# A change to a kernel

A Trainium2 kernel in raw Bass. Each change is traced through the code before it is run; then its result is given, and at the end why.

## The inputs

From the reference program:

~~~python
D_MODEL = 1024
BATCH = 1
SEQ = 2048
DEPTH = 1
HEAD_DIM = 64
N_HEADS = D_MODEL // HEAD_DIM
N_HEADS_A = N_HEADS // 2
N_KV_A = N_HEADS_A // 4
N_HEADS_B = N_HEADS - N_HEADS_A
N_KV_B = N_HEADS_B // 4
D_FF = 4 * D_MODEL
GRID_W = 64
BLOCK = 128
WINDOW = 128
N_BUCKETS = 32
MAX_DISTANCE = 128
ROPE_THETA = 10000.0
EPS = 1e-6
NEG_INF = -1e30
IN_WIDTHS = (N_HEADS_A * HEAD_DIM, N_KV_A * HEAD_DIM, N_KV_A * HEAD_DIM,
             N_HEADS_B * HEAD_DIM, N_KV_B * HEAD_DIM, N_KV_B * HEAD_DIM)
IN_TOTAL = sum(IN_WIDTHS)
kernel_name = "hybrid_axial_global_window_sink_encoder"
_drawn_inputs = setup_inputs
def setup_inputs(seed: int = 0) -> dict:
    key = jax.random.key(seed)
    ks = jax.random.split(key, 16)
    f32 = jnp.float32
    def gain(k, shape):
        return 1.0 + 0.02 * jax.random.normal(k, shape, f32)
    return {
        "x": jax.random.normal(ks[0], (BATCH, SEQ, D_MODEL), f32),
        "w_in": jax.random.normal(ks[1], (DEPTH, D_MODEL, IN_TOTAL), f32) * D_MODEL ** -0.5,
        "w_o": jax.random.normal(ks[2], (DEPTH, D_MODEL, D_MODEL), f32) * D_MODEL ** -0.5,
        "g_pre_mix": gain(ks[3], (DEPTH, D_MODEL)),
        "g_post_mix": gain(ks[4], (DEPTH, D_MODEL)),
        "q_norm_a": gain(ks[5], (DEPTH, HEAD_DIM)),
        "k_norm_a": gain(ks[6], (DEPTH, HEAD_DIM)),
        "sink_b": 0.5 * jax.random.normal(ks[7], (DEPTH, N_HEADS_B), f32),
        "rel_bias": 0.5 * jax.random.normal(ks[8], (N_BUCKETS, N_HEADS_B), f32),
        "g_pre_ffn": gain(ks[9], (DEPTH, D_MODEL)),
        "w_ffn_up": jax.random.normal(ks[10], (DEPTH, D_MODEL, D_FF), f32) * D_MODEL ** -0.5,
        "w_ffn_down": jax.random.normal(ks[11], (DEPTH, D_FF, D_MODEL), f32) * D_FF ** -0.5,
        "g_post_ffn": gain(ks[12], (DEPTH, D_MODEL)),
    }
def setup_inputs(seed=0):
    import zlib
    import numpy as np
    out = dict(_drawn_inputs(seed))
    spreads = {}
    factors = {'g_post_mix': 10.369,
     'q_norm_a': 8.0,
     'k_norm_a': 8.0,
     'sink_b': 64.0,
     'g_pre_ffn': 37.899,
     'g_post_ffn': 59.894}
    for name, (base, spread) in spreads.items():
        noise = np.random.default_rng([zlib.crc32(name.encode()), seed]).standard_normal(out[name].shape)
        drawn = base * np.exp(spread * noise) if base else spread * noise
        out[name] = __import__('jax').numpy.asarray(drawn.astype(out[name].dtype))
    for name, factor in factors.items():
        out[name] = (out[name] * factor).astype(out[name].dtype)
    return out
~~~

## The kernel

This version passes the check below. Parts that the changes do not touch are left out, as marked.

~~~python
from contextlib import ExitStack
import numpy as np
import concourse.bass as bass
from concourse import mybir
F32 = mybir.dt.float32
F32R = mybir.dt.float32r
ACT = mybir.ActivationFunctionType
ALU = mybir.AluOpType
AX = mybir.AxisListType.X
P = 128
D = 1024
SEQ = 2048
FF = 4 * D
HD = 64
HEADS = D // HD
NG = 2
GRP = 4
KT = D // P
NT = SEQ // P
IN_TOTAL = 1536
WINDOW = 128
SPAN = 3 * P
# ... lines 23 to 29 left out
QB = 512
NB = 512
FC = FF // P
CH = 512
NC = SEQ // CH
# ... lines 35 to 48 left out
def make_alloc(nc, ctx):
    def sb(name, shape, dt=F32):
        return ctx.enter_context(nc.sbuf_tensor(name, shape, dt))
    def ps(name, shape):
        return ctx.enter_context(nc.psum_tensor(name, shape, F32))
    def sem(name):
        return ctx.enter_context(nc.semaphore(name))
    return sb, ps, sem
# ... lines 57 to 60 left out
def project(nc, a, scratch):
    TURNED = 768 + P
    BLOCKS = 5
    with ExitStack() as ctx:
        sb, ps, sem = make_alloc(nc, ctx)
# ... lines 66 to 83 left out
        zero = rot[:, 0:NG]
# ... lines 85 to 97 left out
        v_out = flat[:, 20 * P:24 * P].rearrange("p (s g c) -> p s g c", s=2, g=NG)
# ... lines 99 to 101 left out
        def sem(name):
            scratch["early_sems"].append(ctx.enter_context(nc.semaphore(name)))
            return scratch["early_sems"][-1]
# ... lines 105 to 120 left out
        stored = [sem(f"stored{s}") for s in range(2)]
# ... lines 122 to 128 left out
        for g in range(NT // GRP):
            rows = [(4 * g + i, c) for i in range(GRP) for c in range(2)]
            blocks = [("block", BLOCKS * g + j) for j in range(BLOCKS)]
            uses += rows[0:6] + blocks + rows[6:] if g < NT // GRP - 1 else rows + blocks
        for i, use in enumerate(uses):
            bank_of[use] = i % 3
        def width(c):
            return slice(0, NB) if c == 0 else slice(NB, TURNED)
        def block_heads(j):
            return (scratch["q_t"], 8 + 2 * j, slice(HD, 2 * HD), slice(0, HD)) if j < 4 else (scratch["k_t"], NG, slice(0, HD), slice(HD, 2 * HD))
        block = ctx.enter_context(nc.Block())
        @block.sync
        def _(sp):
# ... lines 142 to 144 left out
            def load_w(k):
                if k >= 6:
                    sp.wait_ge(w_lo_made, k - 5)
                for to, of in ((slice(0, 768), slice(0, 768)), (slice(TURNED, IN_TOTAL), slice(768, 1408)), (slice(768, TURNED), slice(1408, IN_TOTAL))):
# ... lines 149 to 166 left out
            def store_turned(t):
# ... lines 168 to 170 left out
                sp.dma_start(k_cols[t][:, 0:NG], qk_t[:, s, 8:10]).then_inc(qk_stored[s], 16)
            def store_block(g, j):
                n = BLOCKS * g + j
                home, first, hi_rows, lo_rows = block_heads(j)
                cols = slice(g * NB, (g + 1) * NB)
                sp.wait_ge(local_lo_made, n + 1)
                for i in range(2):
                    half_rows = slice(i * HD, (i + 1) * HD)
# ... lines 179 to 194 left out
            for s in range(2):
                sp.wait_ge(qk_stored[s], 32 * (NT // 2))
                sp.wait_ge(stored[s], 16 * (NT // 2))
# ... lines 198 to 201 left out
        def _(act):
# ... lines 203 to 213 left out
            def evacuate(t, c):
                s = t % 2
                act.wait_ge(rows_done, 2 * t + c + 1)
                rows = pj[:, bank_of[t, c]]
                if c == 0:
                    at_least(act, head_var_made, t)
                    nc.scalar.activation(squares[:, 0:NB], rows, ACT.Square)
                    at_least(act, post_done, t - 1)
                    at_least(act, v_stored[s], 16 * (t // 2))
                else:
                    nc.scalar.activation(squares[:, NB:], rows[:, 0:P], ACT.Square)
                    at_least(act, stored[s], 16 * (t // 2))
                    nc.scalar.activation(v_out[:, s, :, 0:HD].bitcast(F32R), heads_view(rows[:, P:2 * P], NG), ACT.Copy)
                nc.scalar.activation(proj[:, s, width(c)], pj[:, bank_of[t, c], 0:width(c).stop - width(c).start], ACT.Copy).then_inc(evacuated, 1)
            def store_v(t):
                s = t % 2
                act.wait_ge(evacuated, 2 * t + 2)
                act.dma_start(scratch["v_win"][t + 1], heads_view(proj[:, s, 768:TURNED], NG)).then_inc(v_stored[s], 16)
            def store_global_v(t):
                s = t % 2
                act.wait_ge(v_made, t + 1)
                act.dma_start(scratch["v_glob"][t], v_out[:, s]).then_inc(stored[s], 16)
# ... lines 236 to 278 left out
        def _(pool):
# ... lines 280 to 296 left out
        def _(dve):
# ... lines 298 to 308 left out
            def xt_low(t):
                dve.wait_ge(xt_hi_made, t + 1)
                cols = slice(t % GRP * P, (t % GRP + 1) * P)
# ... lines 312 to 321 left out
            def head_roots(t):
# ... lines 323 to 328 left out
                nc.vector.tensor_tensor(v_out[:, s, :, HD:], heads_view(proj[:, s, 640:768], NG), v_out[:, s, :, 0:HD], ALU.subtract).then_inc(v_made, 1)
            def heads(t):
# ... lines 331 to 376 left out
            for t in range(NT):
# ... lines 378 to 381 left out
                heads(t)
# ... lines 383 to 391 left out
        def _(pe):
# ... lines 393 to 406 left out
            def step(t, c, k):
                cols = slice(t % GRP * P, (t % GRP + 1) * P)
# ... lines 409 to 417 left out
            def local_block(g, j):
# ... lines 419 to 421 left out
                cols = slice(TURNED + j * P, TURNED + (j + 1) * P)
# ... lines 423 to 467 left out
def local_queries(eng, scratch, tile, rows, n, landed):
    b, g = n // NG, n % NG
    heads = slice(8 + GRP * g, 8 + GRP * (g + 1))
    slot = tile[0:rows.stop - rows.start, n % 4]
    eng.dma_start(slot.bitcast(F32).rearrange("p (h c) -> p h c", h=GRP),
                  scratch["q_t"].rearrange("h p (t c) -> t p h c", c=P)[b][rows, heads]).then_inc(landed, 16)
def attend_global(nc, a, scratch):
    ITER = GRP * (SEQ // QB)
    TOTAL = NG * ITER
    UNITS = NT // 2
    HC = SEQ // QB
    QT = QB // P
    PAIRS = QT * SEQ // (2 * NB)
    LAG = 2
    SLOTS = 4
    QS = 4
    EARLY = 3
    BY_ADDS = UNITS - 1
    ADDS = BY_ADDS
    ONE_LOW, ONE_HIGH = HD, HD + 32
    with ExitStack() as ctx:
        sb, ps, _ = make_alloc(nc, ctx)
# ... lines 490 to 498 stand in the diff
        p_lo = sb("p_lo", [P, SLOTS, 2 * QB], F32R)
        p_sum = sb("p_sum", [P, 2, 2 * QB])
        part_max = sb("part_max", [P, 2, QT, PAIRS // QT])
        row_max = sb("row_max", [P, 2, QT], F32R)
        o_a = sb("o_a", [P, 2, QB])
        o_b = sb("o_b", [P, 2, QB])
        o_down = sb("o_down", [P, 2, QB])
        o_half = sb("o_half", [P, QB])
        o_sum = sb("o_sum", [P, 2, QB])
        ones_high = sb("g_ones_high", [P, 2 * HD])
        ones_low = sb("g_ones_low", [P, 2 * HD], F32R)
        table = sb("table", [N_BUCKETS + 1, 8])
        onehot = sb("onehot", [N_BUCKETS + 1, 512])
        bias_row = sb("bias_row_sb", [8, 512])
        wkt, wq_all, wq_one = scratch["wkt"], scratch["wq_all"], scratch["wq_one"]
        s_ps = ps("s_ps", [P, 4, NB])
        m_ps = ps("m_ps", [P, 2, NB])
        oa_ps = ps("oa_ps", [P, NB])
# ... lines 517 to 520 left out
        row_stored, row_spread = sem("g_row_stored"), sem("g_row_spread")
        local_filled, local_loaded = sem("g_local_filled"), sem("g_local_loaded")
        k_loaded = [[sem(f"g_k_loaded{g}{c}") for c in range(2)] for g in range(NG)]
        k_low_loaded = [sem(f"g_k_low_loaded{g}") for g in range(NG)]
        v_loaded = [sem(f"g_v_loaded{g}") for g in range(NG)]
        v_copied = sem("g_v_copied")
        q_loaded = [sem(f"g_q_loaded{s}") for s in range(QS)]
        max_product, max_reduced = sem("g_max_product"), sem("g_max_reduced")
        max_ready = sem("g_max_ready")
        max_placed = [sem(f"g_max_placed{s}") for s in range(2)]
        scores_ready, p_hi_ready, probs_ready = sem("g_scores_ready"), sem("g_p_hi_ready"), sem("g_probs_ready")
        p_lo_ready, added = sem("g_p_lo_ready"), sem("g_added")
        high_used, low_used, sum_used = sem("g_high_used"), sem("g_low_used"), sem("g_sum_used")
        oa_kept, ob_kept = sem("g_oa_kept"), sem("g_ob_kept")
        shifted = [sem(f"g_shifted{s}") for s in range(2)]
        summed = sem("g_summed")
        den_stored = [sem(f"g_den_stored{s}") for s in range(2)]
        o_stored = [sem(f"g_o_stored{s}") for s in range(2)]
        def pair_of(n, u):
# ... lines 540 to 545 stand in the diff
            eng.dma_start(kt[0:HD, g, 1].bitcast(F32), scratch["k_t"][g, HD:2 * HD]).then_inc(k_low_loaded[g], 16)
        def load_v(eng, g):
            eng.dma_start(v[:, :, g].bitcast(F32), scratch["v_glob"][:, :, g].rearrange("t p c -> p t c")).then_inc(v_loaded[g], 16)
        block = ctx.enter_context(nc.Block())
        @block.sync
        def _(sp):
            def load_q(n):
                at_least(sp, scores_ready, UNITS * (n - QS + 1))
                sp.dma_start(q_all[:, n % QS].bitcast(F32), q_chunks[n // HC, n % HC]).then_inc(q_loaded[n % QS], 16)
                sp.dma_start(q_max[0:HD, n % QS].bitcast(F32), q_chunks[n // HC, n % HC, HD:2 * HD]).then_inc(q_loaded[n % QS], 16)
            def load_k(g):
                for c in range(2):
                    cols = slice(c * 2 * NB, (c + 1) * 2 * NB)
                    for half in (slice(0, HD), slice(HD, 2 * HD)):
                        sp.dma_start(kt[half, g, 0, cols].bitcast(F32), scratch["k_t"][g, 0:HD, cols]).then_inc(k_loaded[g][c], 16)
            def place_max(n):
                sp.wait_ge(max_ready, n + 1)
                for t in range(QT):
                    row = q_max[HD:HD + 1, n % QS, t * P:(t + 1) * P].bitcast(F32)
# ... lines 565 to 578 left out
            def load_local_keys(c):
                cols = slice(P + c * SEQ // 4, P + (c + 1) * SEQ // 4)
                from_cols = slice(c * SEQ // 4, (c + 1) * SEQ // 4)
                keys = scratch["k_t"].rearrange("g p n -> p g n")[:, NG:, from_cols]
                for half in (slice(0, HD), slice(HD, 2 * HD)):
                    sp.dma_start(wkt[half, :, 0, cols].bitcast(F32), keys[0:HD]).then_inc(local_loaded, 16)
                sp.dma_start(wkt[0:HD, :, 1, cols].bitcast(F32), keys[HD:]).then_inc(local_loaded, 16)
            load_q(0)
            load_k(0)
            load_q(1)
            load_q(2)
            place_max(0)
            for n in range(TOTAL):
                if n % ITER == 1 and n // ITER + 1 < NG:
                    load_k(n // ITER + 1)
                if n % ITER == 2 and n // ITER + 1 < NG:
                    load_k_low(sp, n // ITER + 1)
                    load_v(sp, n // ITER + 1)
                if TOTAL - 16 <= n < TOTAL - 12:
                    load_local_keys(n - TOTAL + 16)
# ... lines 599 to 604 stand in the diff
                    load_q(n + 3)
                if n > 0:
                    shift(n - 1)
                if n + 1 < TOTAL:
                    place_max(n + 1)
                if n == 1:
                    sp.wait_ge(row_ready, 1)
                    sp.dma_start(scratch["bias_row"], bias_row[:]).then_inc(row_stored, 16)
                if 4 <= n < 12:
                    sp.wait_ge(row_stored, 16)
                    sp.dma_start(scratch["bias"][n - 4], scratch["bias_row"][n - 4:n - 3].to_broadcast([P, 512])).then_inc(row_spread, 16)
                if n > 0:
                    store(n - 1)
            shift(TOTAL - 1)
# ... lines 619 to 626 stand in the diff
                sp.wait_ge(den_stored[s], 32 * (TOTAL // 2))
        @block.gpsimd
        def _(pool):
            nc.gpsimd.memset(table[N_BUCKETS:N_BUCKETS + 1], 1.0).then_inc(filled, 1)
            nc.gpsimd.memset(kt[HD:HD + 1, :, 1, :].bitcast(F32), -1.0).then_inc(filled, 1)
            pool.drain()
            nc.gpsimd.memset(v_one[:, :, :, HD:ONE_HIGH].bitcast(F32), 1.0)
            pool.drain()
            nc.gpsimd.memset(v_one[:, :, :, ONE_HIGH:].bitcast(F32), 0.0).then_inc(filled, 1)
            pool.drain()
            nc.gpsimd.memset(ones_high[:, 0:ONE_HIGH], 0.0)
            pool.drain()
            nc.gpsimd.memset(ones_high[:, ONE_HIGH:], 1.0)
            nc.gpsimd.memset(ones_low[:].bitcast(F32), 0.0)
            pool.drain()
            nc.gpsimd.memset(ones_low[:, ONE_LOW:ONE_HIGH].bitcast(F32), 1.0).then_inc(filled, 1)
            pool.drain()
            nc.gpsimd.memset(wkt[HD:HD + 1, :, 1].bitcast(F32), 0.0)
            nc.gpsimd.memset(wq_one[HD:HD + 1].bitcast(F32), 1.0)
            pool.drain()
            for end in (0, SEQ + P):
# ... lines 648 to 660 left out
            for n in range(TOTAL):
                s = n % 2
                for u in range(1, BY_ADDS):
# ... lines 664 to 666 left out
                    pool.wait_ge(p_hi_ready, UNITS * n + u + 1)
                    first = p_hi[:, (UNITS * n) % SLOTS].bitcast(F32) if u == 1 else p_sum[:, s]
                    nc.gpsimd.tensor_tensor(p_sum[:, s], first, p_hi[:, (UNITS * n + u) % SLOTS].bitcast(F32), ALU.add).then_inc(added, 1)
# ... lines 670 to 675 left out
        def _(act):
            def keep_a(n):
                s = n % 2
                act.wait_ge(high_used, UNITS * (n + 1))
# ... lines 680 to 682 left out
            def keep_b(n):
                s = n % 2
                act.wait_ge(low_used, UNITS * (n + 1))
# ... lines 686 to 688 left out
            def exponentials(n, u):
                at = UNITS * n + u
                slot = at % SLOTS
                scored = s_ps[:, 2 * (u % 2):2 * (u % 2) + 2].rearrange("p b c -> p (b c)")
                act.wait_ge(scores_ready, at + 1)
                at_least(act, high_used, at - SLOTS + 1)
                before = at - SLOTS
                if at >= SLOTS and before % UNITS < BY_ADDS:
                    act.wait_ge(added, ADDS * (before // UNITS) + max(before % UNITS, 1))
                nc.scalar.activation(p_hi[:, slot], scored, ACT.Exp).then_inc(p_hi_ready, 1)
                nc.scalar.activation(scored, scored, ACT.Exp).then_inc(probs_ready, 1)
            def copy_v(g):
                act.wait_ge(v_loaded[g], 16)
                nc.scalar.activation(v_one[:, :, g, 0:HD], v[:, :, g, 0:HD].bitcast(F32), ACT.Copy).then_inc(v_copied, 1)
# ... lines 703 to 708 left out
            for n in range(TOTAL):
                for u in range(UNITS):
                    if u == 4 and n % ITER == ITER - 2 and n // ITER + 1 < NG:
                        copy_v(n // ITER + 1)
# ... lines 713 to 723 left out
        def _(dve):
# ... lines 725 to 733 left out
            def low(n, u):
                at = UNITS * n + u
# ... lines 736 to 747 left out
            for n in range(TOTAL):
                for u in range(UNITS):
                    if n > 0 or u > 0:
                        low(n if u else n - 1, (u - 1) % UNITS)
# ... lines 752 to 754 left out
            low(TOTAL - 1, UNITS - 1)
        @block.tensor
        def _(pe):
            def max_products(n, m):
# ... lines 759 to 761 left out
                pe.wait_ge(k_loaded[n // ITER][m % (PAIRS // QT)], 32)
# ... lines 763 to 768 left out
                for e in range(2):
                    last = nc.tensor.matmul(bank[:, e], q_all[:, n % QS, t * P:(t + 1) * P],
                                            kt[:, n // ITER, 0, (c + e) * NB:(c + e + 1) * NB], start=True, stop=True)
                last.then_inc(max_product, 1)
            def scores(n, u):
                at = UNITS * n + u
                g = n // ITER
# ... lines 776 to 782 left out
                for e in range(2):
                    keys = slice((2 * u + e) * P, (2 * u + e + 1) * P)
                    bank = s_ps[:, 2 * (u % 2) + e]
                    nc.tensor.matmul(bank, kt[:, g, 0, keys], q_all[:, n % QS], start=True, stop=False)
                    last = nc.tensor.matmul(bank, kt[0:HD + 1, g, 1, keys], q_max[0:HD + 1, n % QS], start=False, stop=True)
                last.then_inc(scores_ready, 1)
            def weigh(n, u):
                at = UNITS * n + u
                g = n // ITER
                slot = at % SLOTS
                pe.wait_ge(p_hi_ready, at + 1)
                if u == 0 and n % ITER == 0:
# ... lines 795 to 798 left out
                for e in range(2):
                    last = nc.tensor.matmul(oa_ps[:], v[:, 2 * u + e, g], p_hi[:, slot, e * QB:(e + 1) * QB],
                                            start=(u == 0 and e == 0), stop=(u == UNITS - 1 and e == 1))
# ... lines 802 to 807 left out
                for e in range(2):
                    last = nc.tensor.matmul(ob_ps[:], v_one[:, 2 * u + e, g], p_lo[:, slot, e * QB:(e + 1) * QB],
                                            start=(u == 0 and e == 0), stop=(u == UNITS - 1 and e == 1))
# ... lines 811 to 823 left out
            for n in range(TOTAL):
                for u in range(UNITS):
                    at = UNITS * n + u
# ... lines 827 to 830 left out
                    if at >= LAG:
                        weigh((at - LAG) // UNITS, (at - LAG) % UNITS)
                    if u == 4 and n > 0:
                        total(n - 1, False)
            for u in range(UNITS - LAG, UNITS):
                weigh(TOTAL - 1, u)
            pe.wait_ge(ob_kept, TOTAL)
            total(TOTAL - 1, True)
def sum_and_scale_loads(eng, scratch, t, s, landed):
    sums = scratch["o_t"].rearrange("(j e) p (t c) -> t e p j c", e=2, c=P)
    for e in range(2):
        eng.dma_start(scratch["sums"][e * HD:(e + 1) * HD, s], sums[t, e]).then_inc(landed, 16)
    for part in range(2):
        rows = scratch["rden"][part].rearrange("(j e) (t c) -> t e j c", e=2, c=P)
        eng.dma_start(scratch["rd"][part * HD:(part + 1) * HD:32, s].bitcast(F32), rows[t]).then_inc(landed, 16)
def attend_window(nc, a, scratch):
    TOTAL = NT * NG
    QS = 4
    SB = 3
    with ExitStack() as ctx:
        sb, ps, sem = make_alloc(nc, ctx)
# ... lines 852 to 858 stand in the diff
        minus_one = sb("w_minus_one", [P, GRP])
        row_max = sb("w_row_max", [P, 2, GRP])
        neg_max = sb("w_neg_max", [P, 2, GRP])
        sums = sb("w_sums", [P, 2, GRP])
        sink_gap = sb("w_sink_gap", [P, 2, GRP])
        sink_exp = sb("w_sink_exp", [P, 2, GRP])
        den = sb("w_g_den", [P, 2, P])
        den_sum = sb("w_g_den_sum", [P, P])
        rden_all = sb("w_g_rden", [P, P])
        rden_hi = sb("w_g_rden_hi", [P, P], F32R)
# ... lines 869 to 875 stand in the diff
        o = room[:, 2 * GRP * P:2 * GRP * (P + HD)].rearrange("p (s h c) -> p s h c", s=2, h=GRP)
        ta_ps = ps("w_ta", [P, GRP, P])
# ... lines 878 to 884 stand in the diff
        fold_made = sem("w_fold_made")
        den_loaded, den_inverted, rden_stored = sem("w_den_loaded"), sem("w_den_inverted"), sem("w_rden_stored")
        scores_done, biased, max_ready = sem("w_scores_done"), sem("w_biased"), sem("w_max_ready")
# ... lines 888 to 896 stand in the diff
        v_spans = [bass.AP(tensor=v_rows.tensor, offset=v_rows.offset + g * HD,
                           ap=[[P * NG * HD, NT], [NG * HD, P], [P * NG * HD, 3], [1, HD]]) for g in range(NG)]
        block = ctx.enter_context(nc.Block())
        @block.sync
        def _(sp):
            def load_q(n):
                at_least(sp, scores_done, GRP * (n - QS + 1))
                for tile, part in ((q_all, slice(0, 2 * HD)), (q_one, slice(HD, 2 * HD))):
                    local_queries(sp, scratch, tile, part, n, q_loaded[n % QS])
# ... lines 906 to 914 stand in the diff
                sp.dma_start(den[:, j], scratch["den"][j].rearrange("n (t q) -> (n t) q", q=P)).then_inc(den_loaded, 16)
            def store(n, b, g):
                sp.wait_ge(o_ready, n + 1)
                cols = slice(GRP * HD * g, GRP * HD * (g + 1))
                sp.dma_start(scratch["mix"][b][:, cols], o[:, g].rearrange("p h c -> p (h c)")).then_inc(stored[g], 16)
            def step(n, g, b):
                if n > 0 and n + 3 < TOTAL:
                    load_q(n + 3)
                if 0 < n < TOTAL - 1:
                    load_v(n + 1)
                if n == 6:
                    sp.wait_ge(den_inverted, 1)
                    for part, tile in enumerate((rden_hi, rden_lo)):
                        sp.dma_start(scratch["rden"][part].rearrange("h (t q) -> (h t) q", q=P), tile[:].bitcast(F32)).then_inc(rden_stored, 16)
                if 8 <= n < 8 + KT:
                    sp.dma_start(scratch["w_o_raw"][:, n - 8], w_o_tiles[n - 8]).then_inc(ahead_loaded, 16)
                if n == 18:
                    sp.wait_ge(rd_filled, 1)
                    sp.wait_ge(rden_stored, 32)
                    for t in range(2):
                        sum_and_scale_loads(sp, scratch, t, t, ahead_loaded)
                if not (isinstance(n, int) and n < 4):
                    store(n - 4, b - 2, g)
            every(sp, NT, step)
            for n in range(TOTAL - 4, TOTAL):
                store(n, n // NG, n % NG)
                if n == TOTAL - 3:
                    for g in range(NG):
# ... lines 943 to 950 stand in the diff
            nc.gpsimd.memset(one[:], 1.0)
            nc.gpsimd.memset(minus_one[:], -1.0)
            pool.drain()
            def gap(n, s):
                pool.wait_ge(max_ready, n + 1)
                at_least(pool, sink_ready, n - 1)
                nc.gpsimd.tensor_tensor(sink_gap[:, s], sink[:, GRP * s:GRP * (s + 1)], neg_max[:, s], ALU.add).then_inc(gap_ready, 1)
            def denominator(n, s):
                at_least(pool, rden_ready, n)
                pool.wait_ge(sink_ready, n + 1)
                nc.gpsimd.tensor_tensor(total[:], sums[:, s], sink_exp[:, s], ALU.add)
                pool.drain()
                at_least(pool, o_ready, n - 1)
                nc.gpsimd.tensor_tensor(rden[:, s], total[:], minus_one[:], ALU.pow).then_inc(rden_ready, 1)
            def split_v(n, s, b):
                pool.wait_ge(v_loaded[s], 16 * (b + 1))
                at_least(pool, weighed, n - 1)
                nc.gpsimd.tensor_tensor(v[:, s, :, 0:HD], v_in[:, s], spread(one[:].unsqueeze(2), [P, SPAN // P, HD]), ALU.mult)
                pool.drain()
# ... lines 970 to 990 left out
        def _(act):
            def exponentials(n, s):
                act.wait_ge(max_ready, n + 1)
                at_least(act, rden_ready, n - 1)
                for h in range(GRP):
                    nc.scalar.activation(probs[:, s, h], probs[:, s, h], ACT.Exp, bias=neg_max[:, s, h:h + 1],
# ... lines 997 to 1000 left out
                act.wait_ge(p_turned, n + 1)
                at_least(act, weighed, n - 1)
                nc.scalar.activation(pt_hi[:, s], pt_ps[:], ACT.Copy).then_inc(pt_hi_made, 1)
            def keep_o(n, s):
                act.wait_ge(weighed, n + 1)
                at_least(act, o_turned, n - 1)
                nc.scalar.activation(ot[:, s], o_ps[:], ACT.Copy).then_inc(ot_ready, 1)
            exponentials(0, 0)
            def step(n, s, b):
                if not (isinstance(n, int) and n < 2):
                    keep_o(n - 2, s)
                high(n, s)
                if not known(n, TOTAL - 1):
                    exponentials(n + 1, 1 - s)
            every(act, NT, step)
            keep_o(TOTAL - 2, 0)
            keep_o(TOTAL - 1, 1)
        @block.vector
# ... lines 1019 to 1026 stand in the diff
                    nc.vector.tensor_tensor_reduce(probs[:, s, h], s_ps[:, (GRP * n + h) % SB, 0:SPAN], bias[:, head], 1.0,
                                                   sink[:, head:head + 1], ALU.add, ALU.max, row_max[:, s, h:h + 1]).then_inc(biased, 1)
                dve.drain()
                nc.vector.tensor_scalar(neg_max[:, s], row_max[:, s], -1.0, None, ALU.mult).then_inc(max_ready, 1)
            def low(n, s):
                dve.wait_ge(pt_hi_made, n + 1)
                at_least(dve, weighed, n - 1)
                nc.vector.tensor_tensor(pt_lo[:, s], pt_ps[:], pt_hi[:, s].bitcast(F32), ALU.subtract).then_inc(pt_lo_made, 1)
            def finish(n, s, b):
                dve.wait_ge(o_turned, n + 1)
                dve.wait_ge(rden_ready, n + 1)
                at_least(dve, stored[s], 16 * b)
                nc.vector.tensor_tensor(o[:, s], ta_ps[:, :, 0:HD], spread(rden[:, s].unsqueeze(2), [P, GRP, HD]),
                                        ALU.mult).then_inc(o_ready, 1)
            def invert_denominators():
                dve.wait_ge(den_loaded, 32)
                nc.vector.tensor_tensor(den_sum[:], den[:, 0], den[:, 1], ALU.add)
                dve.drain()
                nc.vector.reciprocal(rden_all[:], den_sum[:])
# ... lines 1046 to 1063 left out
        def _(pe):
            def scores(n, s, b, h):
# ... lines 1066 to 1068 left out
                keys = bass.ds(b * P, SPAN)
                qs = slice(h * P, (h + 1) * P)
                nc.tensor.matmul(s_ps[:, (GRP * n + h) % SB, 0:SPAN], q_all[:, n % QS, qs], kt[:, s, 0, keys], start=True, stop=False)
                nc.tensor.matmul(s_ps[:, (GRP * n + h) % SB, 0:SPAN], q_one[0:HD + 1, n % QS, qs], kt[0:HD + 1, s, 1, keys], start=False, stop=True).then_inc(scores_done, 1)
# ... lines 1073 to 1117 left out
def mix_heads(nc, a, scratch):
    with ExitStack() as ctx:
        sb, ps, sem = make_alloc(nc, ctx)
        split_w = scratch["wide"][:].rearrange("p (c e k n) -> p c e k n", c=2, e=2, k=KT)
        w_hi, w_lo = split_w[:, :, 0], split_w[:, :, 1]
        w_raw, heads, sums, rd, pick = (scratch[name] for name in ("w_o_raw", "heads", "sums", "rd", "pick"))
# ... lines 1124 to 1161 left out
        t_hi = scratch["wide"][:].rearrange("p (o k n) -> p o k n", o=8, n=NB)
# ... lines 1163 to 1168 left out
        def _(sp):
            def load_x(t):
                at_least(sp, x1_made, t)
                sp.dma_start(x_in[:], x_tiles[t]).then_inc(x_loaded, 16)
            sp.dma_start(g_post[:], a["g_post_mix"].to_broadcast([P, D])).then_inc(const_in, 16)
            sp.dma_start(g_ffn[:], a["g_pre_ffn"].to_broadcast([P, D])).then_inc(const_in, 16)
            load_x(0)
            def store_x1(t, s):
                sp.wait_ge(x1_made, t + 1)
                sp.dma_start(scratch["x1"][t], x1[:, s]).then_inc(x1_stored[s], 16)
            def store_h(i):
                s = i % 2
                sp.wait_ge(t_made, i + 1)
                blocks = (h[:, s, 0, 0:KT // 2], t_out[:, 1], h[:, s, 0, KT // 2:], h[:, s, 1, 0:KT // 2], t_out[:, 0],
                          t_out[:, 2], h[:, s, 1, KT // 2:])
                for o in range(7) if i < NT // 2 - 1 else (1, 3, 4, 5):
                    to = t_first[:, i, o] if i < NT // 4 else t_tiles[i - NT // 4, o]
                    sp.dma_start(to, blocks[o]).then_inc(h_stored[s], 16)
            def tile(t, s, p):
                if t % 2 == 1 and t > 1:
# ... lines 1189 to 1194 stand in the diff
            every(sp, NT // 2, tile)
            store_h(NT // 2 - 1)
            sp.wait_ge(up_loaded, 16)
            for s in range(2):
                sp.wait_ge(x1_stored[s], 16 * (NT // 2))
                sp.wait_ge(h_stored[s], 112 * (NT // 4))
        @block.gpsimd
        def _(pool):
            for done in scratch["early_sems"]:
                pool.sem_clear(done)
            nc.gpsimd.memset(half[:], -0.5)
            pool.drain()
            def inverse_root(out, value, made, ready, t):
                pool.wait_ge(made, t + 1)
                nc.gpsimd.tensor_tensor(out, value, half[:], ALU.pow).then_inc(ready, 1)
            def tile(t, s, p):
                if not (isinstance(t, int) and t == 0):
                    inverse_root(rstd1[:, 1 - s:2 - s], var1[:, 1 - s:2 - s], var1_made, rstd1_ready, t - 1)
                at_least(pool, y_made, t - 1)
                inverse_root(rstd[:, s:s + 1], var[:, s:s + 1], var_made, rstd_ready, t)
            every(pool, NT // 2, tile)
            inverse_root(rstd1[:, 1:2], var1[:, 1:2], var1_made, rstd1_ready, NT - 1)
        @block.scalar
# ... lines 1218 to 1223 stand in the diff
            def heads_high(t, s):
                act.wait_ge(heads_turned, t + 1)
                at_least(act, proj_done, 2 * (t - 1))
                nc.scalar.activation(ht_hi[:, s, KT // 2:], ht[:], ACT.Copy)
                act.wait_ge(hn_made, t + 1)
                nc.scalar.activation(ht_hi[:, s, 0:KT // 2], sums[:, s], ACT.Copy).then_inc(ht_hi_made, 1)
            def keep_h(t):
                act.wait_ge(xn_turned, t + 1)
                at_least(act, h_stored[t // 2 % 2], 112 * (t // 4))
                nc.scalar.activation(h[:, t // 2 % 2, t % 2], xt[:], ACT.Copy).then_inc(h_kept, 1)
            def square(t, s, c):
                act.drain()
                at_least(act, var_made, t - 1)
                act.wait_ge(proj_done, 2 * t + c + 1)
                at_least(act, x1_stored[s], 16 * (t // 2))
                at_least(act, xn_made, t - 1)
                if t < 2:
                    act.wait_ge(w_lo_made, KT)
                nc.scalar.activation(x1[:, s, c * NB:(c + 1) * NB], pj[:, s, c], ACT.Square, accum_out=ss[:, s, c:c + 1]).then_inc(squared, 1)
# ... lines 1243 to 1282 left out
        def _(dve):
# ... lines 1284 to 1343 left out
        def _(pe):
# ... lines 1345 to 1349 left out
            def turn_heads(t, s, p):
                at_least(pe, heads_loaded[s], 16 * p)
                at_least(pe, ht_lo_made, t)
                for k in range(KT // 2):
                    last = nc.tensor.transpose(ht[:, k], heads[:, s, k * P:(k + 1) * P], ident[:])
# ... lines 1355 to 1396 left out
def ffn_up(nc, a, scratch, sem, pr):
    PAIRS = FC // 2
    GROUPS = 2
    TOTAL = GROUPS * PAIRS
# ... lines 1401 to 1405 left out
    with ExitStack() as ctx:
        sb, _, _ = make_alloc(nc, ctx)
        t_hi = scratch["wide"][:].rearrange("p (o k n) -> p o k n", o=8, n=NB)
# ... lines 1409 to 1648 left out
def ffn_down(nc, a, scratch, out, sem, pr, up):
    HK = FC // 2
    TILES = SEQ // (2 * P)
    P1, P2, P5, P6, P7, P3, P4 = range(7)
    TOTAL = 7 * HK
# ... lines 1654 to 1661 left out
    with ExitStack() as ctx:
        sb, _, _ = make_alloc(nc, ctx)
# ... lines 1664 to 1676 left out
        rows = sb("d_rows", [P, 2, TILES, 2, NB])
# ... lines 1678 to 1694 left out
        c11, c12, c21, c22 = (rows[:, c, :, h] for c in range(2) for h in range(2))
        UNITS = up["units"]
# ... lines 1697 to 1699 left out
        def parts(n):
            p, k = n // HK, 2 * (n % HK)
            even, odd = w_tiles[k], w_tiles[k + 1]
            return {P1: ((0, even[:, 0]),), P2: ((0, odd[:, 0]),), P5: ((slice(0, 2), even),), P6: ((0, odd[:, 1]),),
                    P7: ((0, odd[:, 1]), (1, even[:, 1])), P3: ((slice(0, 2), odd),), P4: ()}[p]
# ... lines 1705 to 1721 left out
        def load(sp, n):
            if n < SLOTS:
                sp.wait_ge(products, 7 * (UNITS - 1) + n + 1)
# ... lines 1725 to 1728 left out
            if n < HK:
                sp.wait_ge(up["s_stored"][n % 2], 48 * (UNITS // 2 if n >= HK - 2 else UNITS // 2 - 1))
            if n == HK:
                for s in range(2):
                    sp.wait_ge(up["s_stored"][s], 48 * (UNITS // 2))
            if n == P5 * HK:
                sp.wait_ge(up["a_sums_stored"], 64 * UNITS)
            sp.dma_start(s_lo[:, n % SLOTS].bitcast(F32), scratch["act"][n // HK, n % HK]).then_inc(s_loaded[n % SLOTS], 16)
        def high(act, n):
# ... lines 1738 to 1744 left out
            if n < SLOTS:
                act.wait_ge(products, 7 * (UNITS - 1) + 2 + n // 2)
# ... lines 1747 to 1756 left out
        def on_sync(sp):
# ... lines 1758 to 1760 left out
            def store(i):
                sp.wait_ge(out_made, i + 1)
                sp.dma_start(out_tiles[2 * (i % TILES) + i // TILES], rows[:, i // TILES, i % TILES]).then_inc(out_stored, 16)
            for n in range(1, TOTAL):
                if n + RAW < TOTAL:
                    load(sp, n + RAW)
                if n == SLOTS:
                    sp.wait_ge(products, 7 * UNITS)
# ... lines 1769 to 1780 left out
        def on_gpsimd(pool):
            pool.wait_ge(products, 7 * UNITS)
# ... lines 1783 to 1788 left out
        def on_scalar(act):
# ... lines 1790 to 1792 left out
            def square(c, t, h):
                act.drain()
                return nc.scalar.activation(junk[:], rows[:, c, t, h], ACT.Square, accum_out=ss[:, c, t, h:h + 1])
# ... lines 1796 to 1815 left out
        def on_vector(dve):
# ... lines 1817 to 1847 left out
            def finish(c, t, h, value):
# ... lines 1849 to 1851 left out
                return nc.vector.scalar_tensor_tensor(out=rows[:, c, t, h], in0=value, scalar=rstd[:, c, t:t + 1],
                                                      in1=x1[:, i % XS, h], op0=ALU.mult, op1=ALU.add)
            for n in range(TOTAL):
# ... lines 1855 to 1873 left out
                if n // HK == P4 and 1 <= t <= TILES:
                    nc.vector.drain()
                    finish(0, t - 1, slice(0, 2), rows[:, 0, t - 1]).then_inc(out_made, 1)
# ... lines 1877 to 1887 left out
        def on_tensor(pe):
            def tile(n, t):
                p, k, s = n // HK, n % HK, n % SLOTS
                if n == 0:
                    free = (("act_made", 4 * (UNITS - 1)), ("p1_kept", UNITS), ("u2_made", UNITS), ("u3_made", UNITS),
                            *(("act_made", 4 * (UNITS - 1) + c + 1) for c in range(4)))
# ... lines 1894 to 1899 left out
                cols = slice(t * P, (t + 1) * P)
# ... lines 1901 to 1921 left out
        def _(sp):
# ... lines 1923 to 1925 left out
        def _(pool):
# ... lines 1927 to 1929 left out
        def _(act):
# ... lines 1931 to 1933 left out
        def _(dve):
# ... lines 1935 to 1937 left out
        def _(pe):
            up["tensor"](pe, first)
            on_tensor(pe)
def build(nc, a, out, kind="Internal"):
    def dram(name, shape):
        return nc.dram_tensor(name, shape, F32, kind=kind).ap()
    scratch = {
        "early_sems": [],
        "q_t": dram("q_turned", [HEADS, P, SEQ]),
        "k_t": dram("k_turned", [2 * NG, P, SEQ]),
        "bias": dram("bias_rows", [8, P, 512]),
        "bias_row": dram("bias_row", [8, 512]),
        "v_glob": dram("v_glob", [NT, P, NG, 2 * HD]),
        "o_t": dram("o_turned", [HEADS // 2, HD, SEQ]),
        "den": dram("den", [2, HEADS // 2 * SEQ // QB, QB]),
        "rden": dram("rden", [2, HEADS // 2, SEQ]),
        "v_win": dram("v_win", [NT + 2, P, NG, HD]),
        "mix": dram("mix", [NT, P, HEADS // 2 * HD]),
        "x1": dram("x1", [NT, P, D]),
        "t": dram("h_blocks", [7, P, KT // 2, NB]),
# ... lines 1958 to 1964 stand in the diff
        with ExitStack() as through:
# ... lines 1966 to 1978 stand in the diff
                scratch["heads"] = sb("m_heads", [P, 2, D // 2])
                scratch["sums"] = sb("m_sums", [P, 2, KT // 2, P])
                scratch["rd"] = sb("m_rd", [P, 2, KT // 2, P], F32R)
                scratch["pick"] = sb("m_pick", [P, P], F32R)
                attend_window(nc, a, scratch)
                mix_heads(nc, a, scratch)
            _, ps, sem = make_alloc(nc, whole)
            pr = ps("f_pr", [P, 8, NB])
            up = ffn_up(nc, a, scratch, sem, pr)
        ffn_down(nc, a, scratch, out, sem, pr, up)
def host_constants():
    freqs = np.float32(ROPE_THETA) ** (-np.arange(16, dtype=np.float32) / np.float32(16))
    pos = np.arange(SEQ)
    ang = np.stack([(pos // GRID_W).astype(np.float32)[:, None] * freqs, (pos % GRID_W).astype(np.float32)[:, None] * freqs], 1)
    c, s = np.cos(ang).astype(np.float32), np.sin(ang).astype(np.float32)
    cos = np.stack([c, c], 2).reshape(SEQ, HD)
    sin = np.stack([-s, s], 2).reshape(SEQ, HD)
    rel = np.arange(512) - 255
# ... lines 1997 to 2014 left out
def kernel(**inputs):
# ... lines 2016 to 2019 left out
    out = nc.dram_tensor("out", (1, SEQ, D), F32, kind="ExternalOutput").ap()
# ... lines 2021 to 2023 left out
~~~

## The check

Each version is built for the chip and then run in the instruction-level simulator with its race detector on. The run must end, and the outputs must be finite and agree with the reference within bounds. A version can fail by a data race, a semaphore race, a deadlock, NaN or inf, wrong values, a read of memory that it has not written, or a refusal by the build. The simulator fills memory that was never written with NaN and refuses most reads of bytes that still belong to an earlier tile.

## Change 1, to the kernel above

~~~diff
--- before.py
+++ after.py
@@ -490,9 +490,10 @@
         def sem(name):
             scratch["early_sems"].append(ctx.enter_context(nc.semaphore(name)))
             return scratch["early_sems"][-1]
-        kt = sb("kt", [P, NG, 2, SEQ], F32R)
-        v = sb("v", [P, NT, NG, 2 * HD], F32R)
-        v_one = sb("v_one", [P, NT, NG, 2 * HD], F32R)
+        room, keys, values = scratch["wide"], NG * 2 * SEQ, NT * NG * 2 * HD
+        kt = room[:, 0:keys].rearrange("p (g e n) -> p g e n", g=NG, e=2)
+        v = room[:, keys:keys + values].rearrange("p (t g c) -> p t g c", t=NT, g=NG)
+        v_one = room[:, keys + values:keys + 2 * values].rearrange("p (t g c) -> p t g c", t=NT, g=NG)
         q_all = sb("q_all", [P, QS, QB], F32R)
         q_max = sb("q_max", [P, QS, QB], F32R)
         p_hi = sb("p_hi", [P, SLOTS, 2 * QB], F32R)
@@ -540,6 +541,9 @@
             return n + (2 if u >= UNITS - EARLY else 1), (u + EARLY) % UNITS
         def first_bank(m):
             return (m_ps, s_ps[:, 0:2], s_ps[:, 2:4])[m % 3][:, 0:2]
+        rows = scratch["bias"]
+        bias_tiles = bass.AP(tensor=rows.tensor, offset=rows.offset + P - 1, ap=[[511, P], [P * 512, 8], [1, SPAN]])
+        window_bias = kt[:, 0].rearrange("p e n -> p (e n)")[:, 0:8 * SPAN].rearrange("p (h n) -> p h n", h=8)
         q_chunks = scratch["q_t"].rearrange("h p (c q) -> h c p q", q=QB)
         o_chunks = scratch["o_t"].rearrange("h p (c q) -> h c p q", q=QB)
         def load_k_low(eng, g):
@@ -599,6 +603,10 @@
                 if TOTAL - 12 <= n < TOTAL - 8:
                     for tile, rows in ((wq_all, slice(0, 2 * HD)), (wq_one, slice(HD, 2 * HD))):
                         local_queries(sp, scratch, tile, rows, n - TOTAL + 12, local_loaded)
+                if n == TOTAL - 7:
+                    sp.wait_ge(row_spread, 16 * 8)
+                    sp.wait_ge(scores_ready, UNITS * ITER)
+                    sp.dma_start(window_bias.bitcast(F32), bias_tiles).then_inc(local_loaded, 16)
                 if n == TOTAL - 8:
                     sp.dma_start(scratch["sink"][:], a["sink_b"].to_broadcast([P, 8])).then_inc(local_loaded, 16)
                 if n + 3 < TOTAL:
@@ -619,8 +627,7 @@
             store(TOTAL - 1)
             sp.wait_ge(ob_kept, TOTAL + 1)
             sp.dma_start(scratch["den"][1, TOTAL - 1:TOTAL], o_b[ONE_HIGH:ONE_HIGH + 1, TOTAL % 2]).then_inc(den_stored[TOTAL % 2], 16)
-            sp.wait_ge(row_spread, 16 * 8)
-            sp.wait_ge(local_loaded, 16 * (4 * 3 + 4 * 2 + 1))
+            sp.wait_ge(local_loaded, 16 * (4 * 3 + 4 * 2 + 2))
             sp.wait_ge(local_filled, 2)
             for s in range(2):
                 sp.wait_ge(o_stored[s], 16 * (TOTAL // 2))
@@ -852,7 +859,7 @@
         kt, q_all, q_one, ident, sink = (scratch[name] for name in ("wkt", "wq_all", "wq_one", "ident", "sink"))
         v_in = sb("wv_in", [P, 2, SPAN // P, HD])
         v = sb("wv", [P, 2, SPAN // P, 2 * HD], F32R)
-        bias = sb("bias", [P, 8, SPAN])
+        bias = scratch["wide"][:, 0:8 * SPAN].bitcast(F32).rearrange("p (h n) -> p h n", h=8)
         fold = sb("w_fold", [P, HD])
         probs = sb("wprobs", [P, 2, GRP, SPAN])
         one = sb("w_one", [P, 1])
@@ -869,7 +876,7 @@
         rden_lo = sb("w_g_rden_lo", [P, P], F32R)
         total = sb("w_den", [P, GRP])
         rden = sb("w_rden", [P, 2, GRP])
-        turned = scratch["wide"][:, 0:4 * 3 * GRP * P].rearrange("p (e s k c) -> p e s k c", e=2, s=2, k=3)
+        turned = scratch["wide"][:, 8 * SPAN:8 * SPAN + 4 * 3 * GRP * P].rearrange("p (e s k c) -> p e s k c", e=2, s=2, k=3)
         pt_hi, pt_lo = turned[:, 0], turned[:, 1]
         room = scratch["up_first"][:].rearrange("p k c -> p (k c)")
         ot = room[:, 0:2 * GRP * P].rearrange("p (s n) -> p s n", s=2)
@@ -878,7 +885,6 @@
         pt_ps = ps("w_ptp", [P, 3, NB])
         s_ps = ps("w_s", [P, SB, NB])
         o_ps = ps("w_o", [P, NB])
-        bias_in = [sem(f"w_bias_in{g}") for g in range(NG)]
         q_loaded = [sem(f"w_q_loaded{s}") for s in range(QS)]
         v_loaded = [sem(f"w_v_loaded{s}") for s in range(2)]
         v_split = sem("w_v_split")
@@ -888,9 +894,7 @@
         exps_done, gap_ready, sink_ready, rden_ready = sem("w_exps_done"), sem("w_gap_ready"), sem("w_sink_ready"), sem("w_rden_ready")
         p_turned, pt_hi_made, pt_lo_made = sem("w_p_turned"), sem("w_pt_hi_made"), sem("w_pt_lo_made")
         weighed, ot_ready, o_turned, o_ready = sem("w_weighed"), sem("w_ot_ready"), sem("w_o_turned"), sem("w_o_ready")
-        stored = [sem(f"w_stored{s}") for s in range(2)]
-        rows = scratch["bias"]
-        bias_tiles = bass.AP(tensor=rows.tensor, offset=rows.offset + P - 1, ap=[[511, P], [P * 512, 8], [1, SPAN]])
+        stored = scratch["heads_stored"]
         v_rows = scratch["v_win"]
         w_o_tiles = a["w_o"].rearrange("l (k p) n -> (l k) p n", p=P)
         ahead_loaded, rd_filled = sem("w_ahead_loaded"), sem("w_rd_filled")
@@ -906,9 +910,6 @@
             def load_v(n):
                 at_least(sp, v_split, n - 1)
                 sp.dma_start(v_in[:, n % NG], v_spans[n % NG][n // NG]).then_inc(v_loaded[n % NG], 16)
-            for g in range(NG):
-                heads = slice(GRP * g, GRP * (g + 1))
-                sp.dma_start(bias[:, heads], bias_tiles[:, heads]).then_inc(bias_in[g], 16)
             load_v(0)
             load_v(1)
             for j in range(2):
@@ -943,8 +944,6 @@
                         sp.wait_ge(stored[g], 16 * (NT - 2))
                     for t in range(2):
                         sp.dma_start(scratch["heads"][:, t], scratch["mix"][t]).then_inc(ahead_loaded, 16)
-            for g in range(NG):
-                sp.wait_ge(stored[g], 16 * NT)
             sp.wait_ge(ahead_loaded, 16 * (KT + 2 + 2 * 4))
         @block.gpsimd
         def _(pool):
@@ -1019,8 +1018,6 @@
         def _(dve):
             def bias_and_max(n, s):
                 at_least(dve, p_turned, n - 1)
-                if n < NG:
-                    dve.wait_ge(bias_in[n], 16)
                 for h in range(GRP):
                     head = GRP * s + h
                     dve.wait_ge(scores_done, GRP * n + h + 1)
@@ -1189,6 +1186,8 @@
                     store_h(t // 2 - 1)
                 store_x1(t, s)
                 if t == NT // 2:
+                    for g in range(NG):
+                        sp.wait_ge(scratch["heads_stored"][g], 16 * NT)
                     sp.dma_start(scratch["up_first"][:], a["w_ffn_up"].rearrange("l (k p) (m c) -> (l m) p k c", p=P, c=2 * P)[0]).then_inc(up_loaded, 16)
                 if not known(t, NT - 1):
                     load_x(t + 1)
@@ -1218,6 +1217,9 @@
         def _(act):
             def load_heads(t, s):
                 at_least(act, heads_turned, t - 1)
+                if t >= NT - 2:
+                    for g in range(NG):
+                        act.wait_ge(scratch["heads_stored"][g], 16 * NT)
                 act.dma_start(heads[:, s], scratch["mix"][t]).then_inc(heads_loaded[s], 16)
                 at_least(act, ht_lo_made, t - 1)
                 sum_and_scale_loads(act, scratch, t, s, sums_loaded[s])
@@ -1958,7 +1960,8 @@
         "act": dram("act_blocks", [7, FC // 2, P, 2 * NB]),
     }
     with ExitStack() as whole:
-        sb, _, _ = make_alloc(nc, whole)
+        sb, _, sem = make_alloc(nc, whole)
+        scratch["heads_stored"] = [sem(f"w_stored{s}") for s in range(NG)]
         scratch["ident"] = sb("ident", [P, P])
         scratch["sink"] = sb("sink", [P, 8])
         project(nc, a, scratch)
@@ -1966,13 +1969,13 @@
             sb, _, _ = make_alloc(nc, through)
             scratch["t_first"] = sb("u_t_lo", [P, 7, KT // 2, NB], F32R)
             scratch["up_first"] = sb("u_w_first", [P, KT, 2 * P])
+            scratch["wide"] = sb("wide", [P, 8 * KT // 2 * NB], F32R)
             shared = scratch["t_first"][:].rearrange("p o k n -> p (o k n)")
             keys, queries = 4 * (SEQ + 2 * P), 4 * GRP * P
             scratch["wkt"] = shared[:, 0:keys].rearrange("p (g e n) -> p g e n", g=NG, e=2)
             scratch["wq_all"] = shared[:, keys:keys + queries].rearrange("p (s n) -> p s n", s=4)
             scratch["wq_one"] = shared[:, keys + queries:keys + 2 * queries].rearrange("p (s n) -> p s n", s=4)
             attend_global(nc, a, scratch)
-            scratch["wide"] = sb("wide", [P, 8 * KT // 2 * NB], F32R)
             with ExitStack() as ahead:
                 sb, _, _ = make_alloc(nc, ahead)
                 scratch["w_o_raw"] = sb("wo_raw", [P, KT, D])
~~~

### Trace

1. Hunks in order.
- `attend_global`: `kt`, `v`, `v_one` become views of `scratch["wide"]`.
- New `bias_tiles` and `window_bias` (a view of `kt[:, 0]`).
- Sync at `n == TOTAL - 7`: two waits and one DMA, counted on `local_loaded`.
- Tail: the `row_spread` wait goes and the `local_loaded` target rises by one DMA.
- `attend_window`: `bias` is a view of `wide`, and `turned` moves up by `8 * SPAN`. `bias_in`, its DMAs and its DVE wait go. `stored` becomes `scratch["heads_stored"]`, and the final `stored` wait goes.
- `mix_heads`: waits on `heads_stored` before the `up_first` load and in `load_heads` for `t >= NT - 2`.
- `build`: two semaphores are allocated in `whole`, and `wide` is allocated before `attend_global`.

2. Do the views fit? `wide` has 8*4*512 = 16384 elements. `kt` takes 2*2*2048 = 8192, `v` 16*2*128 = 4096, `v_one` 4096: exactly 16384. The element type stays F32R, and each view keeps the shape of the tensor it replaces, so matmul slices such as `kt[:, g, 0, keys]` are the same operands. The local `keys` in `scores` is that function's own. In sync, `rows` is bound by a `for` inside `_`, while `bias_tiles` was already formed outside.

3. Space. The three removed tensors held 32 + 16 + 16 = 64 KiB per partition, and `wide` holds 64 KiB, so the sum in `attend_global` does not grow. In the window phase `wide` was already live and the 12 KiB `bias` tensor is gone. `project` runs before `wide` is entered.

4. Target of the new DMA. `kt[:, 0]` has e stride 2048 and unit n, so its flattening is contiguous. 8*384 = 3072 of 4096 elements are taken, at `wide[:, 0:3072]`. The window reads `scratch["wide"][:, 0:8 * SPAN].bitcast(F32)` as (h, n) with the same strides. The source pattern's last element is 127 + 127*511 + 383 = 65407, inside head 0's 65536, and the head step is P*512. Source and target are both [128, 8, 384]. Partitions come from dim 0 on the SBUF side.

5. Does anything still read `kt[:, 0]` when it is overwritten? ITER = 16, TOTAL = 32, UNITS = 8, so the DMA sits at n = 25. It waits for `scores_ready` >= 128, which is all scores of n = 0..15. Each n's maximum products are computed ahead of its scores (`pair_of` gives n + 1 or n + 2), and their use of group 0 is `n // ITER` = 0. The Trainium skill's TensorE page says that MATMULs start and complete in program order, so products issued before that last score are finished too. Group 1 keys lie at 4096 and above. The Pool memset of row 64 touches `kt[64, 0, 1]`, which overlaps elements 2048..3071 of that row. It is an early fill whose value the group-0 scores read; the PE lines that wait on `filled` are left out and unchanged. No printed later instruction writes group 0.

6. Is the DRAM bias complete? `row_spread` gets eight DMAs at n = 4..11, total 128. The wait for `16 * 8` is the full count, so no partial completion can pass it. All are issued well before n = 25 on the same queue, and the score wait refers to PE work that needs nothing issued later: no cycle arises.

7. Count of `local_loaded`: four key chunks times three = 12, four query chunks times two = 8, sink 1, bias 1: 22. The tail waits for 16*(12+8+2) = 352, the full sum. The bias is therefore landed before the block ends, which closes the removed `bias_in` waits on DVE. The removed tail wait on `row_spread` is subsumed by the one at n = 25.

8. Overlap inside the window: `turned` has 2*2*3*512 = 6144 elements at 3072..9215, clear of `bias` at 0..3071 and inside 16384. `v` and `v_one` bytes are dead by then, since PE finished in the earlier block. `mix_heads` takes all of `wide` for split weights in its own block, after DVE's last bias read.

9. The removed final wait on `stored`: which stores can outlive the window block? `finish` waits `at_least(dve, stored[s], 16 * b)` before writing `o[:, s]`, and `store` follows `o_ready`. So store b of group g is issued only after stores 0..b-1 of that group are complete. Suspicion: in the tail at n = TOTAL - 3 = 29, group 0 has issued b = 14, so could 16*14 = 224 be made up partly by store 14's increments? No: store 14 could not be issued until 224 had been reached by stores 0..13 alone. Group 1 follows the same rule. Thus `mix[0..13]` are landed when the block ends. Only b = 14 and b = 15 are unguaranteed.

10. Readers of those two. `load_heads` at t = 14 and 15 waits both semaphores to 16*16 = 256. Each group makes 16 stores, so this is the full count. At t = 2..13 no wait is needed by step 9. Tiles 0 and 1 were loaded ahead. Could `t` be a run-time value, making `t >= NT - 2` unusable? The body of `every` is left out; `square` in the same engine's block already branches on `t < 2`. If the test were taken every time, the wait would merely be early and still be met.

11. Sources of the unfinished stores. `o` is `room[:, 1024:1536]` of `up_first`, not of a freed tensor. The next printed write is the `up_first` load at t = 8, now behind waits for 256 on both groups. That DMA's own completion is still covered by `sp.wait_ge(up_loaded, 16)`. Other writes to `up_first` in the mix phase are not among the printed lines.

12. Semaphore lifetime. The old `stored` would have been released with the window's context while increments could be in flight; the new ones are entered in `whole` before `project`. They are not appended to `early_sems`, so Pool's `sem_clear` loop cannot touch them. Each waits on a monotone count from zero. Two `bias_in` semaphores are gone, so the window needs no more than before; earlier and later phases hold two extra. The full total is not printed.

13. Weighing: no fault is met. The riskiest accesses are the bias DMA into live `kt`, closed by `sp.wait_ge(scores_ready, UNITS * ITER)`, and the stores crossing the block end, closed by the `heads_stored` waits for `16 * NT` together with the serial rule in `finish`. Remaining doubt is in unprinted uses of `up_first` and in the semaphore total. The forecast is a pass.

Verdict before the run: it passes the check (chance of passing: 84 in 100).

### Result

The version passed the check.

## Why change 1 passed

A near version read memory that it had not written, or went out of bounds:

~~~text
RuntimeError: Attempt to read data for sbuf tensor wide (id: 52) accessed memory that's potentially conflicting with
  - kt (line 51, 
~~~

From that version to this one:

~~~diff
--- before.py
+++ after.py
@@ -491,7 +491,8 @@
             scratch["early_sems"].append(ctx.enter_context(nc.semaphore(name)))
             return scratch["early_sems"][-1]
-        kt = sb("kt", [P, NG, 2, SEQ], F32R)
-        v = sb("v", [P, NT, NG, 2 * HD], F32R)
-        v_one = sb("v_one", [P, NT, NG, 2 * HD], F32R)
+        room, keys, values = scratch["wide"], NG * 2 * SEQ, NT * NG * 2 * HD
+        kt = room[:, 0:keys].rearrange("p (g e n) -> p g e n", g=NG, e=2)
+        v = room[:, keys:keys + values].rearrange("p (t g c) -> p t g c", t=NT, g=NG)
+        v_one = room[:, keys + values:keys + 2 * values].rearrange("p (t g c) -> p t g c", t=NT, g=NG)
         q_all = sb("q_all", [P, QS, QB], F32R)
         q_max = sb("q_max", [P, QS, QB], F32R)
@@ -1969,4 +1970,5 @@
             scratch["t_first"] = sb("u_t_lo", [P, 7, KT // 2, NB], F32R)
             scratch["up_first"] = sb("u_w_first", [P, KT, 2 * P])
+            scratch["wide"] = sb("wide", [P, 8 * KT // 2 * NB], F32R)
             shared = scratch["t_first"][:].rearrange("p o k n -> p (o k n)")
             keys, queries = 4 * (SEQ + 2 * P), 4 * GRP * P
@@ -1975,5 +1977,4 @@
             scratch["wq_one"] = shared[:, keys + queries:keys + 2 * queries].rearrange("p (s n) -> p s n", s=4)
             attend_global(nc, a, scratch)
-            scratch["wide"] = sb("wide", [P, 8 * KT // 2 * NB], F32R)
             with ExitStack() as ahead:
                 sb, _, _ = make_alloc(nc, ahead)
~~~

The riskiest point is that the bias is written in `attend_global` through `window_bias`, a view of `kt[:, 0]`, and read in `attend_window` as `scratch["wide"][:, 0:8 * SPAN]`. This holds because `kt = room[:, 0:keys]...` is itself a view of `scratch["wide"]`, allocated before `attend_global(nc, a, scratch)`. Writer and reader then name one tensor, elements 0 to 3071, with equal strides.

In the near version `kt` was its own `sb("kt", ...)`, released with `attend_global`, and `wide` was allocated afterwards. No line wrote the bias under the name `wide`. The message names this pair: a read of `wide` touching memory "potentially conflicting with" `kt`. The failing read is likely DVE's bias operand in `bias_and_max`. The rule, that the simulator refuses most reads, through a later tensor, of bytes last written by an earlier one, comes from the stated check and the message. Whether both allocations would share one address on a chip is not run.

The other risks are closed too. `sp.wait_ge(scores_ready, UNITS * ITER)` is 128, so the group 0 keys are finished before the overwrite. The `local_loaded` target of 352 covers the bias DMA. The `heads_stored` waits for 256 cover the last stores.

The trace in hindsight. The forecast was right. Steps 2 to 4 decided it: `kt` is a view of `wide`, and writer and reader meet at elements 0 to 3071. They did not say why one name matters, and step 13 ranked other accesses as riskiest.

Step 9 is false where it says "Only b = 14 and b = 15 are unguaranteed". `finish` for b = 15 waits for `stored[s]` at 16 * 15 = 240 before `o_ready`. Store 15 is issued only after that, so 240 comes from stores 0 to 14 alone. Only b = 15 can be in flight when the block ends.

Steps 10 and 11 rested partly on the left-out bodies of `every` and the mix phase. The result settles the doubt about the semaphore total and, in the simulator, the doubt about unprinted uses of `up_first`.

To carry over. When data is preloaded in one phase for a read in the next, check that both phases reach the bytes through one allocation, and not through two tensors that may share the address.
